# A change to a kernel

A Trainium2 kernel in raw Bass. Each change is traced through the code before it is run; then its result is given, and at the end why.

## The inputs

From the reference program:

~~~python
D_MODEL = 2048
BATCH = 1
SEQ = 256
DEPTH = 1
GRID_W = 64
CTX_LEN = 256
EPS = 1e-6
MLA_HEADS = 8
MLA_NOPE = 128
MLA_ROPE = 64
MLA_V = 128
MLA_Q_RANK = 512
MLA_KV_RANK = 512
MLA_SCALE = (MLA_NOPE + MLA_ROPE) ** -0.5
ROPE_BASE = 10000.0
NA_HEADS = 4
NA_HEAD_DIM = 128
NA_KH = 8
NA_KW = 16
NA_SCALE = NA_HEAD_DIM ** -0.5
FN_GROUPS = 4
FN_CH = 128
MLA_WIDTH = MLA_HEADS * MLA_V
NA_WIDTH = NA_HEADS * NA_HEAD_DIM
FN_WIDTH = FN_GROUPS * FN_CH
MIX_WIDTH = MLA_WIDTH + NA_WIDTH + FN_WIDTH
IN_SPLITS = (MLA_Q_RANK, MLA_KV_RANK, MLA_ROPE, NA_WIDTH, NA_WIDTH, NA_WIDTH, FN_WIDTH)
IN_COLS = sum(IN_SPLITS)
D_FF = 5632
CONV_W = 3
Q_BLOCK = 128
HEAD_DIM = 64
A_Q_HEADS = 16
A_KV_HEADS = 4
A_GROUP = A_Q_HEADS // A_KV_HEADS
WINDOW = 128
B_HEADS = 16
BLOCK = 128
D_FF_2 = ((8 * D_MODEL // 3 + 255) // 256) * 256
A_Q_W = A_Q_HEADS * HEAD_DIM
A_KV_W = A_KV_HEADS * HEAD_DIM
B_W = B_HEADS * HEAD_DIM
IN_WIDTH = sum(IN_SPLITS_2)
_drawn_inputs = setup_inputs
def setup_inputs(seed=0):
    out = dict(first_inputs(seed))
    for name, value in second_inputs(seed + 1).items():
        if name != "x":
            out[name + "_2"] = value
    return out
def setup_inputs(seed=0):
    import zlib
    import numpy as np
    out = dict(_drawn_inputs(seed))
    spreads = {}
    factors = {'g_attn': 7.577,
     'g_ffn': 3.292,
     'g_q': 8.0,
     'g_kv': 8.0,
     'na_rpb': 8.0,
     'conv_b': 4.058,
     'norm_mix_g_2': 5.144,
     'sink_logits_2': 17.777,
     'norm_ffn_g_2': 4.065,
     'norm_final_g_2': 7.653}
    for name, (base, spread) in spreads.items():
        noise = np.random.default_rng([zlib.crc32(name.encode()), seed]).standard_normal(out[name].shape)
        drawn = base * np.exp(spread * noise) if base else spread * noise
        out[name] = __import__('jax').numpy.asarray(drawn.astype(out[name].dtype))
    for name, factor in factors.items():
        out[name] = (out[name] * factor).astype(out[name].dtype)
    return out
~~~

## The kernel

This version passes the check below. Parts that the changes do not touch are left out, as marked.

~~~python
from contextlib import ExitStack
import numpy as np
import concourse.bass as bass
from concourse import mybir
F32 = mybir.dt.float32
F32R = mybir.dt.float32r
ALU = mybir.AluOpType
ACT = mybir.ActivationFunctionType
AX_X = mybir.AxisListType.X
P = 128
D = 2048
T = 256
KT = D // P
FF = 5632
FT = FF // P
R = 4
LEAD = R
CH = 1024
GW = 512
CPG = KT // 2
EPS = 1e-6
BIG = 1e30
MLA_H, NOPE, ROPE, VD, RANK = 8, 128, 64, 128, 512
RT = RANK // P
MLA_SCALE = (NOPE + ROPE) ** -0.5
NA_H, NA_ROWS, GRID_W, NA_KH, NA_KW = 4, 4, 64, 8, 16
NA_SCALE = 128 ** -0.5
FN_G = 4
# ... lines 29 to 33 left out
def _vec(name, n):
    VEC[name] = (VEC["_n"] if "_n" in VEC else 0, n)
    VEC["_n"] = VEC[name][0] + n
for _name, _n in (("c", KT), ("c_ctx", KT), ("b_mod", 6 * KT), ("g_attn", KT), ("g_ffn", KT),
                  ("g_q", RT), ("g_kv", RT), ("conv_w", 3 * 2 * FT), ("conv_b", 2 * FT),
                  ("g_final", KT), ("g_mix2", KT), ("g_ffn2", KT), ("g_final2", KT),
                  ("sink", 2 * A_H), ("eps", 1)):
    _vec(_name, _n)
NV = VEC["_n"]
STAGES = [("mod1", 8, CPG), ("cq", 1, CPG), ("ckv", 1, CPG), ("kr", 1, 2), ("qn", 1, CPG), ("kn", 1, CPG),
          ("vn", 1, CPG), ("f", 1, CPG), ("uq", 4, 2), ("ukv", 4, 2), ("out", 4, CPG),
          ("up", 22, CPG), ("down", 4, FT // 2),
          ("qa", 2, CPG), ("kva", 1, CPG), ("qkb", 4, CPG), ("vb", 2, CPG), ("gates", 8, CPG),
          ("bra", 4, 4), ("brb", 4, 4), ("out2", 4, CPG), ("up2", 22, CPG), ("down2", 4, FT // 2)]
BASE = {}
N_CHUNKS = 0
for _s, _g, _n in STAGES:
    BASE[_s] = N_CHUNKS
    N_CHUNKS += _g * _n
N_EXTRA = 4 * D // GW * CPG
EXTRA = {}
_pace = [t for _s, t in (("cq", 1.6), ("ckv", 3.2), ("kr", 6.4), ("qn", 1.6), ("kn", 3.2), ("vn", 3.2), ("f", 1.6))
         for _ in range(2 if _s == "kr" else CPG)]
_spare = 0.0
_left = 64
for _i in range(len(_pace) + 4):
    if _i >= 10 and _left:
        _spare += _pace[_i - 6] - 1
        _n = min(int(_spare), 3, _left)
        if _n:
            EXTRA[BASE["cq"] + _i] = _n
            _spare -= _n
            _left -= _n
assert _left == 0, _left
for _i in range(CPG):
    EXTRA[BASE["ukv"] + CPG // 2 + _i] = 2
for _i in range(16):
    EXTRA[BASE["out"] + 5 + _i * 3 // 2] = 1
IN_X = 10
TURN = 2 * CPG
UP_X = 8
for _j in range(UP_X):
    for _i in (2, 5, 8, 11):
        EXTRA[BASE["up"] + _j * TURN + _i] = 1
# ... lines 78 to 82 left out
    for _ in range(EXTRA.get(_c, 0)):
# ... lines 84 to 95 left out
for _s, _n in (("cq", 4), ("ckv", 8), ("kr", 2), ("qn", 4), ("kn", 8), ("uq", 12), ("ukv", 16),
               ("out", 16), ("up", 88), ("down", 16), ("qa", 8), ("kva", 2), ("qkb", 16),
               ("gates", 32), ("bra", 16), ("brb", 16), ("out2", 16), ("up2", 88), ("down2", 16)):
    SUMS[_s] = N_SUMS
    N_SUMS += _n
ROWS = {}
N_ROWS = 0
for _s, _n in (("vn", 4), ("f", 2), ("ukv", 16), ("kva", 2), ("vb", 4)):
    ROWS[_s] = N_ROWS
    N_ROWS += _n
NORM = {}
_t = 0
for _i, (_s, _n) in enumerate((("x", KT), ("ctx", KT), ("ckv", RT), ("cq", RT),
# ... lines 109 to 113 left out
def host_tables():
# ... lines 115 to 126 left out
    rope = np.zeros((P, 2 * T + P), f)
# ... lines 128 to 133 left out
    base = np.concatenate([np.eye(P, dtype=f), np.ones((P, P), f), pick], axis=1)
# ... lines 135 to 140 left out
    dft = np.concatenate([cl[:P], cl[P:], np.cos(angc) * ortho, -np.sin(angc) * ortho], axis=1).astype(f)
# ... lines 142 to 144 left out
    na_mask = np.where((col >= start) & (col < start + NA_KW), 0.0, -BIG).astype(f)
# ... lines 146 to 148 left out
    stick = np.concatenate([strict, np.zeros((P, P), f), strict, tri], axis=1)
# ... lines 150 to 152 left out
    return dict(base_tab=base, rope_tab=rope, dft_tab=dft, na_mask=na_mask, stick_tab=stick, dist_tab=dist)
def two_blocks(nc, xT, ctxT, vecs_d, w_mod, w_in, w_uq, w_ukv, rpb, w_fnet, w_out, w_up, w_down,
               w_in2, w_bra, w_brb, w_out2, w_up2, w_down2,
               base_tab, rope_tab, dft_tab, na_mask, stick_tab, dist_tab, outT):
    ctx = ExitStack()
    with ctx:
        def sem(name):
            return ctx.enter_context(nc.semaphore(name))
# ... lines 161 to 168 left out
        raw, _ = place("raw", [P, R, CH])
        hi, _ = place("hi", [P, R, CH], F32R)
        lo, _ = place("lo", [P, R, CH], F32R)
        x, _ = place("x", [P, KT, T])
        pair, _ = place("pair", [P, KT, 2, T], F32R)
        tmp, tmp_at = place("tmp", [P, 4, T])
        base, _ = place("base", [P, 2 * P + 2])
        ident, ones, pick = base[:, 0:P], base[:, P:2 * P], base[0:4, 2 * P:2 * P + 2]
        vecs, _ = place("vecs", [P, NV])
        mod, _ = place("mod", [P, 2, 6 * KT])
        csil, _ = place("csil", [P, KT, 2])
        csplit, _ = place("csplit", [P, KT, 4], F32R)
        gain, _ = place("gain", [P, 3, KT])
        std, _ = place("std", [P, T])
        rinv, _ = place("rinv", [P, 2, T])
        small, _ = place("small", [P, 8 * 24])
        rope, rope_at = place("rope", [P, 2 * T + P])
# ... lines 186 to 188 left out
        ctxpair, _ = place("ctxpair", [P, KT, 2, T], F32R, reg)
        cq, _ = place("cq", [P, RT, T], at=reg + 32 * K1)
        mrows, _ = place("mrows", [P, 2, GW], at=reg + 32 * K1)
        ckv, _ = place("ckv", [P, RT, 2, T], at=reg + 36 * K1)
        cqn, _ = place("cqn", [P, RT, 2, T], F32R, reg + 44 * K1)
        ckvn, _ = place("ckvn", [P, 2, RT, 2, T], F32R, reg + 52 * K1)
        kre, _ = place("kre", [P, 2, T], at=reg + 68 * K1)
        kro, _ = place("kro", [P, 2, T], at=reg + 70 * K1)
        qn, _ = place("qn", [P, NA_H, T], at=reg + 72 * K1)
        kn, _ = place("kn", [P, NA_H, 2, T], at=reg + 76 * K1)
        vn, _ = place("vn", [P, 4, GW], at=reg + 84 * K1)
        f_sb, _ = place("f_sb", [P, 2, GW], at=reg + 92 * K1)
        ctx_x, _ = place("ctx_x", [P, KT, T], at=reg + 76 * K1)
        dft, _ = place("dft", [P, 4 * T + 2 * P], at=reg)
        wfn, _ = place("wfn", [P, FN_G, P], at=reg + 5 * K1)
        uv, _ = place("uv", [P, FN_G, 2 * T], at=reg + 7 * K1)
        spec, _ = place("spec", [P, FN_G, T], at=reg + 15 * K1)
        knope, _ = place("knope", [P, MLA_H, 2, T], at=reg)
        v_sb, _ = place("v_sb", [P, 4, MLA_H * VD], at=reg + 16 * K1)
        qnope, _ = place("qnope", [P, MLA_H, T], at=reg + 32 * K1)
        qrope, _ = place("qrope", [P, MLA_H // 2, T], at=reg + 40 * K1)
        prob, _ = place("prob", [P, 2, 2, 2 * T], at=reg + 44 * K1)
        probT, _ = place("probT", [P, 2, 4, T], at=reg + 52 * K1)
        bias, _ = place("bias", [P, NA_H, 2, T], at=reg + 60 * K1)
        late, _ = place("late", [P, 6, GW], at=reg + 76 * K1)
        hid, _ = place("hid", [P, FT, 2, T], F32R, reg)
        sq_acc, _ = place("sq_acc", [P, 2, 2, T], at=reg + 88 * K1)
        sq_slot, _ = place("sq_slot", [P, 2, 2, T], at=reg + 92 * K1)
        gate, _ = place("gate", [P, 4, T], at=reg + 88 * K1)
        val, _ = place("val", [P, 4, T], at=reg + 92 * K1)
        qa, _ = place("qa", [P, PAIRS, T], at=reg)
        ka, _ = place("ka", [P, 2, T], at=reg + 8 * K1)
        va, _ = place("va", [P, 2, A_KV * HD], at=reg + 10 * K1)
        qkb, _ = place("qkb", [P, 2 * PAIRS, T], at=reg + 12 * K1)
        vb, _ = place("vb", [P, 2, B_H * HD], at=reg + 28 * K1)
        gates, _ = place("gates", [P, 2 * KT, T], at=reg + 36 * K1)
        W3 = 3 * P
        sa, _ = place("sa", [P, 2, 2, W3], at=reg + 68 * K1)
        saT, _ = place("saT", [P, 2, 2, W3], at=reg + 74 * K1)
        sp_, _ = place("sp_", [P, 2, 2, W3], at=reg + 80 * K1)
        zb, _ = place("zb", [P, 3, 2, W3], at=reg + 86 * K1)
        lnb, _ = place("lnb", [P, 2, W3], at=tmp_at)
        dist, _ = place("dist", [P, 2 * P], at=tmp_at + 3 * K1)
        stick, _ = place("stick", [P, 4 * P], at=rope_at)
        pair2, _ = place("pair2", [P, KT, 2, T], F32R, reg)
        ps = ctx.enter_context(nc.psum_tensor("ps", [P, 8, 512], F32))
        def vec(name, i=0, n=1, it=None, per=0):
            o = VEC[name][0] + i
            if it is None:
                return vecs[:, o:o + n]
            return vecs[:, bass.ds(it * per + o, n)]
        landed = [sem(f"landed{i}") for i in range(R)]
        s_x, s_ctx, s_vecs, s_tabs = sem("x_landed"), sem("ctx_landed"), sem("vecs_landed"), sem("tabs_landed")
        s_dft, s_bias, s_stick, s_dist = sem("dft_landed"), sem("bias_landed"), sem("stick_landed"), sem("dist_landed")
        mod_rows, mod_turned, hi_ready, lo_ready, weights_used = sem("mod_rows"), sem("mod_turned"), sem("hi_ready"), sem("lo_ready"), sem("weights_used")
        sums_ready, rows_copied = sem("sums_ready"), sem("rows_copied")
        late_zero = sem("late_zero")
        csplit_hi, csplit_lo = sem("csplit_hi"), sem("csplit_lo")
        extra_used, mod_sum, late_mod, x_again = sem("extra_used"), sem("mod_sum"), sem("late_mod"), sem("x_again")
        silu_c, mod_ready, gain_ready = sem("silu_c"), sem("mod_ready"), sem("gain_ready")
        sq_ready, sq_used, std_ready, rinv_ready = sem("sq_ready"), sem("sq_used"), sem("std_ready"), sem("rinv_ready")
        scaled, norm_hi, norm_lo = sem("scaled"), sem("norm_hi"), sem("norm_lo")
        zeroed = sem("zeroed")
        turned, rope_mul, roped = sem("turned"), sem("rope_mul"), sem("roped")
        uv_done, uv_copied, spec_done, spec_copied, fn_done = (sem("uv_done"), sem("uv_copied"), sem("spec_done"),
                                                              sem("spec_copied"), sem("fn_done"))
        o_hi, o_lo = sem("o_hi"), sem("o_lo")
        scores, biased, maxed, negmax = sem("scores"), sem("biased"), sem("maxed"), sem("negmax")
        exps, recips, probs = sem("exps"), sem("recips"), sem("probs")
        flipped, flips_copied, mixed = sem("flipped"), sem("flips_copied"), sem("mixed")
        bias_masked = sem("bias_masked")
        resid = sem("resid")
        centre, sides, silu_done, prod = sem("centre"), sem("sides"), sem("silu_done"), sem("prod")
        hid_hi, hid_lo = sem("hid_hi"), sem("hid_lo")
        tmp_read, qb_scaled, gated, merged = (sem("tmp_read"), sem("qb_scaled"),
                                                         sem("gated"), sem("merged"))
        m_hi, m_lo = sem("m_hi"), sem("m_lo")
        sw_scores, sw_biased, sw_max, sw_neg = sem("sw_scores"), sem("sw_biased"), sem("sw_max"), sem("sw_neg")
        sw_exps, sw_sum, sw_probs, sw_flip, sw_flipc = (sem("sw_exps"), sem("sw_sum"), sem("sw_probs"),
                                                       sem("sw_flip"), sem("sw_flipc"))
        sb_z, sb_zb, sb_ln, sb_sp, sb_suffix, sb_d, sb_a = (sem("sb_z"), sem("sb_zb"), sem("sb_ln"), sem("sb_sp"),
                                                           sem("sb_suffix"), sem("sb_d"), sem("sb_a"))
        sb_step = sem("sb_step")
        sq_piece, sq_added, sq_sum, mix_ms, x_between = (sem("sq_piece"), sem("sq_added"), sem("sq_sum"), sem("mix_ms"),
                                                         sem("x_between"))
        mixed2, o2_hi, o2_lo = sem("mixed2"), sem("o2_hi"), sem("o2_lo")
        stored = sem("stored")
        block = ctx.enter_context(nc.Block())
# ... lines 277 to 290 left out
        def slot(c):
            return position(c) % R
        def load(e, p, dst, src, it=None, per=0):
# ... lines 294 to 302 left out
            e.dma_start(dst, src).then_inc(landed[p % R], 16)
# ... lines 304 to 307 left out
        def pieces(c, *parts):
            r = raw[:, slot(c), :]
            ds = [p[:, c % R, :] for p in parts]
            if BASE["kr"] <= c < BASE["kr"] + 2:
                src = r[:, 0:CH // 2].rearrange("p (k n) -> p k n", n=ROPE)
                ds = [d.rearrange("p (k j n) -> p k j n", j=2, n=ROPE) for d in ds]
                return [[d[:, :, j] for d in ds] + [src] for j in range(2)]
            if BASE["uq"] <= c < BASE["ukv"]:
                n = 2 * 2 * (NOPE + ROPE)
                src = r[:, 0:n].rearrange("p (k m n) -> p k m n", k=2, m=2)
# ... lines 318 to 325 left out
        def split_hi(e, a, b, it=None, per=0):
            for c in range(a, min(b, N_CHUNKS)):
                e.wait_ge(landed[slot(c)], plus(16 * (position(c) // R + 1), it, 16 * loads_per(c, per) // R))
                if c >= R:
                    e.wait_ge(weights_used, plus(c - R + 1, it, per))
# ... lines 331 to 346 left out
        def accumulate(e, a, b, it=None):
            for i in range(a, b):
# ... lines 349 to 352 left out
                for k in range(2):
# ... lines 354 to 357 left out
                    if kt == 0 and g < 12:
                        if 8 <= g < IN_X:
                            e.wait_ge(mod_sum, 1)
                        e.tensor_scalar(acc, w, c, None, ALU.mult).then_inc(extra_used, 1)
# ... lines 362 to 365 left out
        def late_sums(e, a, b, bank):
# ... lines 367 to 372 left out
            r.then_inc(mod_sum, 1)
        def late_bias(e, n, a, b, bank):
            e.wait_ge(mod_sum, n)
# ... lines 376 to 378 left out
        def group(e, c0, n_chunks, kpc, w, jobs, it=None, per=0, need=None):
            for ch in range(n_chunks):
# ... lines 381 to 388 left out
                last.then_inc(weights_used, 1)
# ... lines 390 to 403 left out
        def _(e):
# ... lines 405 to 414 left out
            for c in range(8 * CPG):
# ... lines 416 to 418 left out
                if c == 6:
                    e.dma_start(x[:], xT.rearrange("(t p) n -> p t n", p=P)).then_inc(s_x, 16)
# ... lines 421 to 458 left out
            with e.Fori(0, 4) as j:
                for g in range(2):
                    stream(w_in2, "gates", 4608 + g * GW, g, j, 2 * CPG, 2 * GW)
            for g in range(4):
                stream(w_bra, "bra", g * GW, g, chunks=4)
            for g in range(4):
                stream(w_brb, "brb", g * GW, g, chunks=4)
            with e.Fori(0, 2) as j:
                for g in range(2):
                    stream(w_out2, "out2", g * GW, g, j, 2 * CPG, 2 * GW)
            ffn_stream(w_up2, w_down2, "up2", "down2")
            ov = outT.rearrange("(t p) n -> p t n", p=P)
            for i in range(4):
# ... lines 472 to 496 stand in the diff
                e.wait_ge(norm_lo, sum(NORM[q][3] for q in PAIRED if NORM[q][2] < idx))
            for s in range(n // 2):
                if s0 + s >= 2:
                    e.wait_ge(sq_used, s0 + s - 1)
                e.activation(tmp[:, 2 * ((s0 + s) % 2):2 * ((s0 + s) % 2) + 2, :], src(2 * s), ACT.Square)\
                    .then_inc(sq_ready, 1)
        def squares_root(e, name):
            t0, s0, idx, n = NORM[name]
            e.wait_ge(sq_used, s0 + n // 2)
            if idx >= 1:
                e.wait_ge(rinv_ready, idx)
            e.activation(std[:], ps[:, STAT[name], 0:T], ACT.Sqrt, bias=vec("eps"), scale=1.0 / (n * P))\
                .then_inc(std_ready, 1)
        STAT = {"x": 2, "ctx": 3, "cq": 5, "ckv": 5, "ffn": 0, "fin": 0, "mix2": 1, "ffn2": 0, "fin2": 0}
        def stats(e, name):
            t0, s0, idx, n = NORM[name]
            for s in range(n // 2):
                e.wait_ge(sq_ready, s0 + s + 1)
                for k in range(2):
                    last = e.matmul(ps[:, STAT[name], 0:T], ones, tmp[:, 2 * ((s0 + s) % 2) + k, :],
                                    start=(s == 0 and k == 0), stop=(s == n // 2 - 1 and k == 1))
                last.then_inc(sq_used, 1)
        SQ = {"x": 0, "ctx": 8, "ckv": 16, "ffn": 20, "fin": 28, "ffn2": 44, "fin2": 52}
        def square(e, n, src, scale=None):
            if n >= 2:
                e.wait_ge(sq_added, n - 1)
            if scale is None:
                e.activation(sq_slot[:, n % 2], src, ACT.Square).then_inc(sq_piece, 1)
            else:
                e.activation(sq_slot[:, n % 2, 0], src[:, 0], ACT.Square, scale=scale[:, 0:1])
                e.activation(sq_slot[:, n % 2, 1], src[:, 1], ACT.Square, scale=scale[:, 1:2]).then_inc(sq_piece, 1)
# ... lines 528 to 539 left out
        def root(e, name):
            t0, s0, idx, n = NORM[name]
            e.wait_ge(sq_sum, {"x": 1, "ctx": 2, "ffn": 4, "fin": 5, "ffn2": 7, "fin2": 8}[name])
            if idx >= 1:
                e.wait_ge(rinv_ready, idx)
            e.activation(std[:], ps[:, STAT[name], 0:T], ACT.Sqrt, bias=vec("eps"), scale=1.0 / (n * P))\
                .then_inc(std_ready, 1)
        def inv_rms(e, name, slot=0):
            idx = NORM[name][2]
            e.wait_ge(std_ready, idx + 1)
            e.reciprocal(rinv[:, slot, :], std[:]).then_inc(rinv_ready, 1)
            e.wait_ge(rinv_ready, idx + 1)
        def norm_scale(e, name, t, src, g, slot=0, out=None):
            n = NORM[name][0] + t
            if out is None:
                out = tmp[:, t % 4, :]
            e.scalar_tensor_tensor(out=out, in0=src, scalar=g, in1=rinv[:, slot, :], op0=ALU.mult, op1=ALU.mult)\
                .then_inc(scaled, 1)
        PAIRED = {}
        _n = 0
# ... lines 560 to 563 left out
        def next_split(e, name, t, split):
            if name in AFTER_NORM and t >= 5 and t % 2:
                c = BASE[AFTER_NORM[name]] + LEAD + (t - 5) // 2
                split(e, c, c + (1 if t < KT - 1 else 3))
        def norm_hi_part(e, name, dst, shift=None, tiles=None):
            for t in range(NORM[name][3]) if tiles is None else tiles:
                if t:
                    next_split(e, name, t - 1, split_hi)
                e.wait_ge(scaled, NORM[name][0] + t + 1)
                b = 0.0 if shift is None else shift(t)
                e.activation(dst(t)[:, 0, :], tmp[:, t % 4, :], ACT.Copy if shift is None else ACT.Identity, bias=b)\
                    .then_inc(norm_hi, 1)
            next_split(e, name, NORM[name][3] - 1, split_hi)
        def norm_lo_part(e, name, t, dst, shift=None):
            e.wait_ge(norm_hi, PAIRED[name] + t + 1)
            h = dst(t)[:, 0, :].bitcast(F32)
            if shift is None:
                e.tensor_tensor(dst(t)[:, 1, :], tmp[:, t % 4, :], h, ALU.subtract).then_inc(norm_lo, 1)
            else:
                e.scalar_tensor_tensor(out=dst(t)[:, 1, :], in0=tmp[:, t % 4, :], scalar=shift(t), in1=h,
                                       op0=ALU.add, op1=ALU.subtract).then_inc(norm_lo, 1)
        def norm_apply(e, name, src, g, dst, shift=None, slot=0, a=0, n=None):
            n = NORM[name][3] if n is None else n
            for t in range(a, n + 2):
                if t < n:
                    if t >= 4:
                        e.wait_ge(norm_lo, PAIRED[name] + t - 3)
                    norm_scale(e, name, t, src(t), g(t), slot)
                if t >= a + 2:
                    norm_lo_part(e, name, t - 2, dst, shift)
                    next_split(e, name, t - 2, split_lo)
        SH1, SC1, GT1, SH2, SC2, GT2 = (KT * i for i in range(6))
        def modv(which, off, t, n=1):
            return mod[:, which, off + t:off + t + n]
        SRC = {
            "x": (lambda t: x[:, t, :], lambda t: gain[:, 0, t:t + 1], lambda t: pair[:, t], lambda t: modv(0, SH1, t)),
            "ctx": (lambda t: ctx_x[:, t, :], lambda t: gain[:, 1, t:t + 1], lambda t: ctxpair[:, t],
                    lambda t: modv(1, SH1, t)),
            "cq": (lambda t: cq[:, t, :], lambda t: vec("g_q", t), lambda t: cqn[:, t], None),
            "ffn": (lambda t: x[:, t, :], lambda t: gain[:, 2, t:t + 1], lambda t: pair[:, t], lambda t: modv(0, SH2, t)),
            "mix2": (lambda t: x[:, t, :], lambda t: vec("g_mix2", t), lambda t: pair[:, t], None),
            "ffn2": (lambda t: x[:, t, :], lambda t: vec("g_ffn2", t), lambda t: pair[:, t], None),
        }
# ... lines 607 to 612 stand in the diff
            for v, name in enumerate(("c", "c_ctx")):
                e.activation(csil[:, :, v], vec(name, 0, KT), ACT.Silu).then_inc(silu_c, 1)
            e.wait_ge(silu_c, 2)
            e.activation(csplit[:, :, 0:2], csil[:], ACT.Copy).then_inc(csplit_hi, 1)
            split_hi(e, 0, LEAD)
            for g in range(8):
                for i in range(CPG):
                    split_hi(e, LEAD + g * CPG + i, LEAD + g * CPG + i + 1)
                    if g in (1, 3):
                        if i == 0:
                            e.wait_ge(s_x if g == 1 else s_ctx, 16)
                        square(e, SQ["x" if g == 1 else "ctx"] + i, (x if g == 1 else ctx_x)[:, 2 * i:2 * i + 2, :])
                e.wait_ge(weights_used, (g + 1) * CPG)
                if g >= 2:
                    e.wait_ge(mod_turned, g - 1)
                e.activation(mrows[0:4, g % 2, :], ps[0:4, g % 2, :], ACT.Copy).then_inc(mod_rows, 1)
                if g >= 5:
                    norm_hi_part(e, "x", SRC["x"][2], SRC["x"][3], range(4 * (g - 5), 4 * (g - 4)))
                if g == 2:
                    root(e, "x")
                if g == 4:
                    root(e, "ctx")
            norm_hi_part(e, "x", SRC["x"][2], SRC["x"][3], range(12, KT))
            e_ctx = NORM["ctx"][0]
            for i in range(CPG):
                split_hi(e, BASE["cq"] + LEAD + i, BASE["cq"] + LEAD + i + 1)
                for t in (2 * i, 2 * i + 1):
                    e.wait_ge(scaled, e_ctx + t + 1)
                    e.activation(ctxpair[:, t, 0, :], tmp[:, t % 4, :], ACT.Identity, bias=modv(1, SH1, t))\
                        .then_inc(norm_hi, 1)
            def upto(a, stage, n):
                b = BASE[stage] + n + LEAD
                split_hi(e, a, b)
                return b
# ... lines 647 to 653 left out
            e.wait_ge(rinv_ready, NORM["ckv"][2])
            e.activation(rinv[:].rearrange("p s t -> p (s t)"), ps[:, STAT["ckv"], :], ACT.Sqrt, bias=vec("eps"),
                         scale=1.0 / RANK).then_inc(std_ready, 1)
            at = upto(at, "kr", 1)
            for t in range(RT):
                e.wait_ge(scaled, NORM["ckv"][0] + t + 1)
                e.activation(ckvn[:, :, t, 0, :], tmp[:, 2 * (t % 2):2 * (t % 2) + 2, :], ACT.Copy).then_inc(norm_hi, 1)
# ... lines 661 to 664 left out
            norm_hi_part(e, "cq", SRC["cq"][2])
# ... lines 666 to 668 left out
            e.wait_ge(weights_used, BASE["vn"] + CPG)
# ... lines 670 to 672 left out
            e.wait_ge(weights_used, BASE["f"] + CPG)
# ... lines 674 to 682 left out
            for g in range(4):
                e.wait_ge(weights_used, BASE["ukv"] + 2 * (g + 1))
# ... lines 685 to 688 left out
            for i in range(HEADS + 2):
# ... lines 690 to 698 left out
                if i < HEADS:
                    for t in range(2):
# ... lines 701 to 704 left out
                        src = ps[:, 2 * (i % 2) + t, :] if i < MLA_H else prob[:, i % 2, t, :]
# ... lines 706 to 737 left out
            def ffn(s_up, s_down, n_ffn, conv):
                b = BASE[s_up]
                def turn(j, j0):
                    b = BASE[s_up] + TURN * j0
                    def centre_tap(group, buf, m):
                        e.activation(buf[:, m, :], tmp[:, m, :], ACT.Identity,
                                     bias=vec("conv_b", FT * group + m + 4 * j0, 1, j, 4),
# ... lines 745 to 749 left out
                    for m in range(4):
# ... lines 751 to 755 left out
                        else:
                            e.activation(gate[:, m, :], tmp[:, m, :], ACT.Silu).then_inc(silu_done, 1)
# ... lines 758 to 774 left out
            e.activation(std[:], rinv[:, 1, :], ACT.Sqrt, bias=vec("eps")).then_inc(std_ready, 1)
            norm_hi_part(e, "mix2", SRC["mix2"][2])
            for g in range(2):
                for m in range(4):
                    e.wait_ge(sums_ready, SUMS["qa"] + 4 * g + m + 1)
                    e.activation(qa[:, 4 * g + m, :], tmp[:, m, :], ACT.Copy, scale=HD ** -0.5).then_inc(tmp_read, 1)
# ... lines 781 to 785 left out
            e.wait_ge(weights_used, BASE["kva"] + CPG)
# ... lines 787 to 793 left out
            for g in range(2):
                b = BASE["vb"] + g * CPG + LEAD
                split_hi(e, b, b + CPG)
                e.wait_ge(weights_used, BASE["vb"] + (g + 1) * CPG)
# ... lines 798 to 800 left out
            with e.Fori(0, 4) as j:
                for g in range(2):
                    split_hi(e, b + g * CPG, b + (g + 1) * CPG, j, 2 * CPG)
                    for m in range(4):
                        e.wait_ge(sums_ready, plus(SUMS["gates"] + 4 * g + m + 1, j, 8))
                        e.activation(gates[:, bass.ds(j * 8 + 4 * g + m, 1), :].rearrange("p a t -> p (a t)"),
                                     tmp[:, m, :], ACT.Sigmoid).then_inc(tmp_read, 1)
            e.wait_ge(tmp_read, 8 + 2 * KT)
            e.dma_start(dist[:], dist_tab).then_inc(s_dist, 16)
            e.preload_act_table_set("natural_log_exp_and_others")
            for i in range(PAIRS + 2):
                if i < PAIRS:
# ... lines 813 to 819 left out
                    e.activation(lnb[:], lnb[:], ACT.Ln, bias=1.0).then_inc(sb_ln, 1)
# ... lines 821 to 828 left out
                if i < PAIRS:
# ... lines 830 to 832 left out
                    for h in range(2):
                        for b_ in range(2):
                            q = slice(0, P) if b_ == 0 else slice(P, W3)
                            k = 2 * h + b_
                            e.activation(sa[:, i % 2, h, q], sa[:, i % 2, h, q], ACT.Exp,
                                         bias=small[:, 136 + k:137 + k],
# ... lines 839 to 848 left out
            for g in range(4):
                b = BASE["brb"] + g * 4 + LEAD
                split_hi(e, b, b + 4)
                for m in range(4):
                    t = 4 * g + m
                    e.wait_ge(merged, t + 1)
                    e.activation(pair2[:, t, 0, :], gates[:, t, :], ACT.Copy).then_inc(m_hi, 1)
            onto_x(BASE["out2"] + LEAD, "out2", CPG, resid_squares("out2", SQ["ffn2"]))
            root(e, "ffn2")
            norm_hi_part(e, "ffn2", SRC["ffn2"][2])
# ... lines 859 to 861 left out
        @block.vector
        def _(e):
# ... lines 864 to 868 left out
            for g in range(8):
                for i in range(4 if g else 0, CPG):
                    split_lo(e, LEAD + g * CPG + i, LEAD + g * CPG + i + 1)
                    if g in (1, 3):
                        add_square(e, SQ["x" if g == 1 else "ctx"] + i, tmp[:, 0:2, :], i == 0)
                if g == 3:
                    inv_rms(e, "x", 0)
                if g == 5:
                    inv_rms(e, "ctx", 1)
# ... lines 878 to 884 stand in the diff
                        if g in (0, 2):
                            add_square(e, SQ["x" if g == 0 else "ctx"] + i, tmp[:, 0:2, :], i == 0)
                e.wait_ge(mod_turned, g + 1)
                o = (KT + 4 * g) % (2 * KT)
                e.tensor_tensor(mod[:, :, o:o + 4], ps[:, 4 + g % 2, 0:8].rearrange("p (m v) -> p v m", v=2),
                                vec("b_mod", o, 4).unsqueeze(1).to_broadcast([P, 2, 4]), ALU.add)\
                    .then_inc(mod_ready, 1)
                if g == 3:
                    e.wait_ge(mod_ready, 4)
                    for w in range(2):
                        e.scalar_tensor_tensor(out=gain[:, w, :], in0=mod[:, w, SC1:SC1 + KT], scalar=1.0,
                                               in1=vec("g_attn", 0, KT), op0=ALU.add, op1=ALU.mult)\
                            .then_inc(gain_ready, 1)
# ... lines 898 to 910 stand in the diff
                b = BASE[stage] + n + LEAD
                split_lo(e, a, b)
                return b
            def sum_out(bank, out):
                e.tensor_reduce(out, ps[:, bank, :].rearrange("p (s t) -> p t s", s=2), AX_X, ALU.add)\
                    .then_inc(sums_ready, 1)
            at = BASE["cq"] + LEAD + CPG
            e.wait_ge(weights_used, BASE["cq"] + CPG)
            for m in range(4):
                sum_out(m, cq[:, m, :])
            at = upto(at, "ckv", CPG - 1)
            e.wait_ge(weights_used, BASE["ckv"] + CPG)
# ... lines 923 to 930 left out
            e.reciprocal(rinv[:], rinv[:]).then_inc(rinv_ready, 1)
            e.wait_ge(rinv_ready, NORM["ckv"][2] + 1)
            for t in range(RT + 1):
                if t < RT:
                    if t >= 2:
                        e.wait_ge(norm_lo, PAIRED["ckv"] + t - 1)
                    e.scalar_tensor_tensor(out=tmp[:, 2 * (t % 2):2 * (t % 2) + 2, :], in0=ckv[:, t],
                                           scalar=vec("g_kv", t), in1=rinv[:], op0=ALU.mult, op1=ALU.mult)\
                        .then_inc(scaled, 1)
                if t:
                    u = t - 1
                    e.wait_ge(norm_hi, PAIRED["ckv"] + u + 1)
                    e.tensor_tensor(ckvn[:, :, u, 1, :], tmp[:, 2 * (u % 2):2 * (u % 2) + 2, :],
                                    ckvn[:, :, u, 0, :].bitcast(F32), ALU.subtract).then_inc(norm_lo, 1)
            e.wait_ge(weights_used, BASE["kr"] + 2)
            e.wait_ge(s_tabs, 32)
            e.wait_ge(zeroed, 2)
# ... lines 948 to 951 left out
            e.tensor_copy(kre[0:64, 1, :], qn[0:64, 0, :]).then_inc(roped, 1)
            e.tensor_copy(kro[64:P, 1, :], qn[64:P, 0, :]).then_inc(roped, 1)
# ... lines 954 to 957 left out
            e.tensor_tensor(qn[:, 1, :], qn[:, 3, :], cos, ALU.mult).then_inc(rope_mul, 1)
            e.tensor_tensor(qn[:, 2, :], ps[:, 7, 0:T], sin, ALU.mult).then_inc(rope_mul, 1)
            e.wait_ge(rope_mul, 2)
            e.tensor_tensor(kre[0:64, 0, :], qn[0:64, 1, :], qn[0:64, 2, :], ALU.add).then_inc(roped, 1)
            e.tensor_tensor(kro[64:P, 0, :], qn[64:P, 1, :], qn[64:P, 2, :], ALU.add).then_inc(roped, 1)
            e.wait_ge(roped, 4)
            at = upto(at, "qn", CPG - 1)
            e.wait_ge(weights_used, BASE["qn"] + CPG)
# ... lines 966 to 968 left out
            e.wait_ge(weights_used, BASE["kn"] + CPG)
# ... lines 970 to 974 left out
            for g in range(4):
                e.wait_ge(weights_used, BASE["uq"] + 2 * (g + 1))
# ... lines 977 to 982 left out
            for g in range(4):
# ... lines 984 to 986 left out
                e.tensor_tensor(tmp[:, g % 2, :], ps[:, g, 0:T], sin, ALU.mult).then_inc(rope_mul, 1)
                e.tensor_tensor(qrope[:, g, :], qrope[:, g, :], cos, ALU.mult).then_inc(roped, 1)
                e.wait_ge(rope_mul, 3 + g)
                e.wait_ge(roped, 5 + 2 * g)
                e.tensor_tensor(qrope[:, g, :], qrope[:, g, :], tmp[:, g % 2, :], ALU.add).then_inc(roped, 1)
# ... lines 992 to 998 left out
            for g in range(4):
                e.wait_ge(weights_used, BASE["ukv"] + 2 * (g + 1))
# ... lines 1001 to 1004 left out
            for i in range(HEADS + 2):
                if i == 1:
                    e.wait_ge(s_bias, 16 * NA_ROWS)
                    e.wait_ge(s_dft, 48)
# ... lines 1009 to 1012 left out
                if i < HEADS:
                    for t in range(2):
                        n = 2 * i + t
                        e.wait_ge(scores, n + 1)
                        if i >= MLA_H:
# ... lines 1018 to 1024 left out
                            e.tensor_scalar(pb[:, T:2 * T], bk[:, T:2 * T], NA_SCALE, None, ALU.mult).then_inc(biased, 1)
# ... lines 1026 to 1031 left out
                        e.tensor_scalar(small[:, 24 + n:25 + n], small[:, n:n + 1],
                                        -(MLA_SCALE if i < MLA_H else 1.0), None, ALU.mult).then_inc(negmax, 1)
# ... lines 1034 to 1038 left out
                if i < HEADS:
                    for t in range(2):
# ... lines 1041 to 1045 left out
                        e.tensor_scalar(pb, pb, small[:, 72 + n:73 + n], None, ALU.mult).then_inc(probs, 1)
            late_bias(e, 2, 8, IN_X, 4)
            def residual(stage, g, gt, it=None, per_t=0, tiles=range(4)):
                for m in tiles:
# ... lines 1050 to 1057 left out
                    e.scalar_tensor_tensor(out=xt, in0=tmp[:, m, :], scalar=1.0 if gv is None else gv, in1=xt,
                                           op0=ALU.mult, op1=ALU.add).then_inc(resid, 1)
            def onto_x(at, stage, size, gt, end, squared):
                b = BASE[stage]
                for g in range(4):
# ... lines 1063 to 1065 left out
                    e.wait_ge(weights_used, b + (g + 1) * size)
                    if stage == "out" and g == 0:
                        e.wait_ge(x_again, 16)
# ... lines 1069 to 1085 left out
            e.memset(late[:, 0:4, :], 0.0).then_inc(late_zero, 1)
            e.wait_ge(late_zero, 1)
# ... lines 1088 to 1090 left out
            e.scalar_tensor_tensor(out=gain[:, 2, :], in0=mod[:, 0, SC2:SC2 + KT], scalar=1.0,
                                   in1=vec("g_ffn", 0, KT), op0=ALU.add, op1=ALU.mult).then_inc(gain_ready, 1)
            e.wait_ge(gain_ready, 3)
            inv_rms(e, "ffn")
            norm_apply(e, "ffn", *SRC["ffn"])
            def ffn(s_up, s_down, n_ffn, conv, gt, then):
                u = SUMS[s_up]
                def turn(j, j0):
                    b = BASE[s_up] + TURN * j0
                    def taps(group, buf, m):
                        e.wait_ge(centre, plus(4 * group + m + 1 + 8 * j0, j, 8))
                        e.scalar_tensor_tensor(out=buf[:, m, 1:T], in0=tmp[:, m, 0:T - 1],
                                               scalar=vec("conv_w", FT * group + m + 4 * j0, 1, j, 4),
                                               in1=buf[:, m, 1:T], op0=ALU.mult, op1=ALU.add).then_inc(sides, 1)
# ... lines 1105 to 1109 left out
                    def product(m):
# ... lines 1111 to 1116 left out
                        e.tensor_tensor(val[:, m, :], val[:, m, :] if conv else tmp[:, m, :], gate[:, m, :],
                                        ALU.mult).then_inc(prod, 1)
# ... lines 1119 to 1123 left out
                    e.wait_ge(weights_used, plus(b + CPG, j, 2 * CPG))
# ... lines 1125 to 1133 left out
                    e.wait_ge(weights_used, plus(b + 2 * CPG, j, 2 * CPG))
# ... lines 1135 to 1156 left out
            e.tensor_tensor(rinv[:, 1, :], rinv[:, 0, :], rinv[:, 0, :], ALU.mult).then_inc(mix_ms, 1)
            e.wait_ge(mix_ms, 1)
            e.wait_ge(sq_sum, 6)
            e.scalar_tensor_tensor(out=rinv[:, 1, :], in0=ps[:, STAT["mix2"], 0:T], scalar=1.0 / D, in1=rinv[:, 1, :],
                                   op0=ALU.mult, op1=ALU.mult).then_inc(mix_ms, 1)
            def block1_out(t):
                e.scalar_tensor_tensor(out=x[:, t, :], in0=x[:, t, :], scalar=vec("g_final", t), in1=rinv[:, 0, :],
                                       op0=ALU.mult, op1=ALU.mult).then_inc(x_between, 1)
# ... lines 1165 to 1167 left out
            for t in range(KT + 2):
                if t + 4 < KT:
                    block1_out(t + 4)
                if t < KT:
                    if t >= 4:
                        e.wait_ge(norm_lo, PAIRED["mix2"] + t - 3)
# ... lines 1174 to 1178 left out
            for g in range(2):
# ... lines 1180 to 1182 left out
                e.wait_ge(weights_used, BASE["qa"] + (g + 1) * CPG)
# ... lines 1184 to 1189 left out
            e.wait_ge(weights_used, BASE["kva"] + CPG)
# ... lines 1191 to 1193 left out
            with e.Fori(0, 2) as j:
                for g in range(2):
                    split_lo(e, b + LEAD + g * CPG, b + LEAD + (g + 1) * CPG, j, 2 * CPG)
                    e.wait_ge(weights_used, plus(b + (g + 1) * CPG, j, 2 * CPG))
# ... lines 1198 to 1203 left out
            with e.Fori(0, 4) as j:
                for g in range(2):
                    split_lo(e, b + LEAD + g * CPG, b + LEAD + (g + 1) * CPG, j, 2 * CPG)
                    e.wait_ge(weights_used, plus(b + (g + 1) * CPG, j, 2 * CPG))
# ... lines 1208 to 1210 left out
            e.wait_ge(tmp_read, 8 + 2 * KT)
            e.wait_ge(s_dist, 16)
            e.wait_ge(s_stick, 16)
            for i in range(PAIRS + 2):
                if i < PAIRS:
# ... lines 1216 to 1218 left out
                    for h in range(2):
                        s = -SLOPES[2 * i + h]
                        o = sa[:, i % 2, h]
                        e.scalar_tensor_tensor(out=o[:, 0:P], in0=dist[:, P:2 * P], scalar=s, in1=ps[:, h, 0:P],
                                               op0=ALU.mult, op1=ALU.add).then_inc(sw_biased, 1)
# ... lines 1224 to 1657 left out
def lay_out(inputs):
# ... lines 1659 to 1680 left out
    out = dict(
        xT=np.ascontiguousarray(g["x"][0].T), ctxT=np.ascontiguousarray(g["ctx"][0].T), vecs=vecs,
        w_mod=g["w_mod"][0], w_in=g["w_in"][0], w_uq=g["w_uq"][0], w_ukv=g["w_ukv"][0], rpb=toeplitz(g["na_rpb"][0]),
        w_fnet=g["w_fnet"][0], w_out=g["w_out"][0], w_up=g["w_up"][0], w_down=g["w_down"][0],
# ... lines 1685 to 1702 left out
~~~

## The check

Each version is built for the chip and then run in the instruction-level simulator with its race detector on. The run must end, and the outputs must be finite and agree with the reference within bounds. A version can fail by a data race, a semaphore race, a deadlock, NaN or inf, wrong values, a read of memory that it has not written, or a refusal by the build. The simulator fills memory that was never written with NaN and refuses most reads of bytes that still belong to an earlier tile.

## Change 1, to the kernel above

~~~diff
--- before.py
+++ after.py
@@ -472,25 +472,6 @@
                 e.wait_ge(scaled, NORM["fin2"][0] + 4 * (i + 1))
                 e.dma_start(ov[:, 4 * i:4 * i + 4, :], x[:, 4 * i:4 * i + 4, :]).then_inc(stored, 16)
             e.wait_ge(stored, 64)
-        @block.gpsimd
-        def _(e):
-            e.dma_start(base[:], base_tab).then_inc(s_tabs, 16)
-            e.dma_start(rope[:], rope_tab).then_inc(s_tabs, 16)
-            e.memset(kre[64:P, :, :], 0.0).then_inc(zeroed, 1)
-            e.memset(kro[0:64, :, :], 0.0).then_inc(zeroed, 1)
-            e.wait_ge(weights_used, BASE["f"])
-            e.dma_start(dft[:], dft_tab).then_inc(s_dft, 16)
-            e.dma_start(wfn[:], w_fnet.rearrange("g c d -> c g d")).then_inc(s_dft, 16)
-            e.wait_ge(weights_used, BASE["out"])
-            e.dma_start(tmp[:, 3, 0:GRID_W], na_mask).then_inc(s_dft, 16)
-            for r in range(NA_ROWS):
-                a0 = NA_KH - 1 - r
-                src = rpb[:, :, a0:a0 + NA_ROWS, :].rearrange("w h a c -> w h (a c)")
-                e.dma_start(bias[(r % 2) * GRID_W:(r % 2 + 1) * GRID_W, :, r // 2, :], src).then_inc(s_bias, 16)
-            e.wait_ge(mod_sum, 2)
-            e.dma_start(x[:], xT.rearrange("(t p) n -> p t n", p=P)).then_inc(x_again, 16)
-            e.wait_ge(weights_used, BASE["gates"])
-            e.dma_start(stick[:], stick_tab).then_inc(s_stick, 16)
         def squares(e, name, src, bank_free=None):
             t0, s0, idx, n = NORM[name]
             if name not in ("x", "ctx"):
@@ -607,6 +588,33 @@
         def sq_src(v):
             return lambda t: v[:, t:t + 2, :]
         RES = {"out": 0, "down": 16, "out2": 32, "down2": 48}
+        @block.gpsimd
+        def _(e):
+            e.dma_start(base[:], base_tab).then_inc(s_tabs, 16)
+            e.dma_start(rope[:], rope_tab).then_inc(s_tabs, 16)
+            e.memset(kre[64:P, :, :], 0.0).then_inc(zeroed, 1)
+            e.memset(kro[0:64, :, :], 0.0).then_inc(zeroed, 1)
+            e.wait_ge(gain_ready, 2)
+            e.wait_ge(rinv_ready, 2)
+            for name, slot in (("x", 0), ("ctx", 1)):
+                src, g, _, _ = SRC[name]
+                for t in range(KT):
+                    if name == "ctx" or t >= 4:
+                        e.wait_ge(norm_lo, PAIRED[name] + (t - 3 if t >= 4 else 0))
+                    norm_scale(e, name, t, src(t), g(t), slot)
+            e.wait_ge(weights_used, BASE["f"])
+            e.dma_start(dft[:], dft_tab).then_inc(s_dft, 16)
+            e.dma_start(wfn[:], w_fnet.rearrange("g c d -> c g d")).then_inc(s_dft, 16)
+            e.wait_ge(weights_used, BASE["out"])
+            e.dma_start(tmp[:, 3, 0:GRID_W], na_mask).then_inc(s_dft, 16)
+            for r in range(NA_ROWS):
+                a0 = NA_KH - 1 - r
+                src = rpb[:, :, a0:a0 + NA_ROWS, :].rearrange("w h a c -> w h (a c)")
+                e.dma_start(bias[(r % 2) * GRID_W:(r % 2 + 1) * GRID_W, :, r // 2, :], src).then_inc(s_bias, 16)
+            e.wait_ge(mod_sum, 2)
+            e.dma_start(x[:], xT.rearrange("(t p) n -> p t n", p=P)).then_inc(x_again, 16)
+            e.wait_ge(weights_used, BASE["gates"])
+            e.dma_start(stick[:], stick_tab).then_inc(s_stick, 16)
         @block.scalar
         def _(e):
             e.wait_ge(s_vecs, 16)
@@ -878,7 +886,8 @@
                 if g >= 5:
                     e.wait_ge(mod_ready, g)
                     e.wait_ge(gain_ready, 2)
-                    norm_apply(e, "x", *SRC["x"], a=4 * (g - 5), n=4 * (g - 4))
+                    for t in range(4 * (g - 5), 4 * (g - 4)):
+                        norm_lo_part(e, "x", t, SRC["x"][2], SRC["x"][3])
                 if g < 7:
                     for i in range(4):
                         split_lo(e, LEAD + (g + 1) * CPG + i, LEAD + (g + 1) * CPG + i + 1)
@@ -898,13 +907,11 @@
             e.wait_ge(mod_ready, 8)
             e.wait_ge(gain_ready, 2)
             src, g_, dst, shift = SRC["x"]
-            norm_apply(e, "x", src, g_, dst, shift, a=12)
+            for t in range(12, KT):
+                norm_lo_part(e, "x", t, dst, shift)
             src, g_, dst, shift = SRC["ctx"]
             for i in range(CPG):
                 split_lo(e, BASE["cq"] + LEAD + i, BASE["cq"] + LEAD + i + 1)
-                for t in (2 * i, 2 * i + 1):
-                    e.wait_ge(norm_lo, PAIRED["ctx"] + t - 3)
-                    norm_scale(e, "ctx", t, src(t), g_(t), 1)
                 for t in (2 * i, 2 * i + 1):
                     norm_lo_part(e, "ctx", t, dst, shift)
             def upto(a, stage, n):
~~~

### Trace

1. Hunks in order.
- Hunk 1 removes the Pool block from its old place.
- Hunk 2 puts it back after `SRC`. It adds waits `gain_ready` 2 and `rinv_ready` 2, then 32 `norm_scale` calls that read `x`, `ctx_x`, `gain[:, 0/1]` and `rinv[:, 0/1]`, write `tmp[:, t % 4]` and increment `scaled`.
- Hunk 3, Vector at g >= 5: `norm_apply` for x becomes only `norm_lo_part`.
- Hunk 4, the Vector tail: x tiles 12 to 15 get lo parts only. In the ctx loop the `norm_lo` wait and `norm_scale` go.

2. Names. `SRC`, `norm_scale`, `PAIRED` and `NORM` are bound before the new block. Inside it `slot`, `src` and `g` are locals, and `norm_scale` never calls the outer `slot(c)`. The old DMA lines are unchanged in text and order.

3. Operand legality. `scalar_tensor_tensor` on Pool takes fp32 operands, all in SBUF: `x`, `gain`, `rinv`, `tmp`. No PSUM operand appears, so the rule that GpSimd has no PSUM access is kept. The Trainium skill does not say whether Pool accepts this particular opcode. That remains a modest risk.

4. Are the inputs written before Pool reads them? `rinv_ready` 2 comes from `inv_rms(e, "ctx", 1)` at Vector g=5. It waits on `std_ready` 2, which ACT's `root` signals after its `s_x` and `s_ctx` waits. That covers `x`, `ctx_x` and both `rinv` slots. `gain_ready` 2 covers both gain rows. The square sums that used `tmp[:, 0:2]` precede `sq_sum` 2, which `root` awaits.

5. `tmp` slot reuse. Pool x t=4 waits for `norm_lo` 1, meaning tile 0's lo is finished, and that lo waited for tile 0's hi. At t=15 it waits for 12, so tile 11 is finished. ctx t=0 waits for `PAIRED["ctx"]`, that is 16 with x before ctx, so slot 0 is free of x tile 12. ctx t=15 waits for 28. Each overwrite is covered by a wait of its own.

6. Mixed incrementers of `scaled`. Pool makes increments 1 to 32 and Vector makes the ckv ones. Vector reaches ckv only after lo of ctx tile 15, which needs its hi, which needs `scaled` 32. The counts cannot mix. The same chain puts ACT's later write of `rinv[:]` after all Pool reads, since ACT itself waited for the 32nd.

7. Deadlock? At g=5 Vector runs `inv_rms` ctx before the lo parts. Pool then scales tiles 0 to 3, ACT at its g=5 makes hi 0 to 3, and Vector makes lo. Pool t=4 to 7 run ahead on lo 1 to 4. ACT at g=6 consumes them. At the tail, ACT hi 12 to 15 feed Vector lo 12 to 15. No circle shows. The dropped `next_split` matters only if x is in `AFTER_NORM`, whose lines are left out. ACT and Vector both split cq chunks explicitly in their ctx loops, which would be double work if x were listed.

8. What else went with Vector's `norm_scale`? The wait `e.wait_ge(mod_ready, g)` stood before it, and Vector's program order put each `scaled` increment behind the earlier writes of `mod`. ACT's hi part reads `mod` through `b = 0.0 if shift is None else shift(t)`, with `modv(0, SH1, t)` as bias, yet its only wait is `e.wait_ge(scaled, ...)`. Does `scaled` still imply that `mod` is written?

9. Who writes which columns: `o = (KT + 4 * g) % (2 * KT)`. At g=4, o=0; g=5, o=4; g=6, o=8; g=7, o=12. In each Vector iteration this write comes after the x part (at g >= 5) and after the next four `split_lo` calls (at g < 7), behind `wait_ge(mod_turned, g + 1)`.

10. Tiles 0 to 3. The g=4 write precedes `inv_rms` ctx on Vector's in-order queue, and that instruction follows `mod_ready` waits only loosely, but its own increment comes later in the queue. There is no strong finding here.

11. Tiles 4 to 7, ACT at g=6. `mod` columns 4 to 7 come from the Vector g=5 write. Pool's `scaled` 5 needs `norm_lo` 1, and `scaled` 8 needs `norm_lo` 4. Vector makes both in iteration g=5, ahead of that iteration's `mod` write. So `scaled` 5 to 8 carry no knowledge of the write.

12. Could another ACT wait supply the order? At g=6 ACT waits for `weights_used` 56 and `mod_turned` 5. PE's chunks 48 to 55 need lo from Vector: iteration g=5 splits 48 to 51 in its first loop and 52 to 55 in the `if g < 7` loop, both before the g=5 `mod` write. `mod_turned` 5 concerns g=4 and is PE's signal, not Vector's. Nothing on ACT asks for `mod_ready` 6. PE's own waits are left out. A bank-reuse wait for turning g=5 into bank 5 would need only the g=3 read (`mod_ready` 4).

13. The last piece is clearer. After the g loop ACT runs `norm_hi_part(..., range(12, KT))`, reading `mod` columns 12 to 15, which Vector writes at g=7 behind `mod_turned` 8. `scaled` 13 needs only `norm_lo` 9 and `scaled` 16 only 12, all from Vector's g=7 lo parts of tiles 8 to 11, again before that write. ACT's last other wait is `mod_turned` 6 at g=7. Vector's `wait_ge(mod_ready, 8)` after the loop used to guard `norm_scale` of tiles 12 on; now it guards only Vector's lo part. ACT's read and Vector's write of the same `mod` bytes have no chain between them.

14. ctx biases `modv(1, SH1, t)`: Pool's ctx scales wait for `norm_lo` 16, which Vector signals after `mod_ready` 8. Those reads are ordered.

15. Weighing. The forecast is a data race on `mod` between ACT's bias read and Vector's `tensor_tensor`, for x tiles 4 to 15. The missing order holds on every schedule, so a race detector would report it. A read of `mod` before it is written would need ACT to win the timing, which is possible near tile 12 but ranks lower. A build refusal of the Pool opcode is a smaller alternative.

Verdict before the run: it fails with a data race (chance of passing: 6 in 100).

### Result

The version was refused by the build.

~~~text
ValueError: I-2416: Engine Pool is invalid for TensorScalarPtr instruction. Must be DVE. A scalar_tensor_tensor runs only on the Vector engine (DVE), and the compiler refuses the program. Use nc.vector.scalar_tensor_tensor
  line 1707, in kernel: two_blocks(nc, *args)
  line 591, in two_blocks: @block.gpsimd
  line 604, in _: norm_scale(e, name, t, src(t), g(t), slot)
  line 537, in norm_scale: e.scalar_tensor_tensor(out=out, in0=src, scalar=g, in1=rinv[:, slot, :], op0=ALU.mult, op1=ALU.mult)\
~~~

## Trying a fix

The build refuses `norm_scale` as called from the new Pool block: its `e.scalar_tensor_tensor`, at line 537, becomes a TensorScalarPtr instruction, and the message allows that form only on DVE. The call `norm_scale(e, name, t, src(t), g(t), slot)` at line 604 set it off. Keeping the scaling on Pool needs another form: two `tensor_tensor` products, first by the broadcast gain, then by `rinv`, with a semaphore wait between them because the second reads the first's result. `norm_scale` itself stays, since Vector's `norm_apply` uses it. A second fault waits behind the refusal: deciding steps 11 and 13 hold. ACT's bias columns need `mod_ready` g at g = 5 to 7 and 8 for tiles 12 to 15, so ACT must wait for these counts itself.

~~~diff
--- before.py
+++ after.py
@@ -249,4 +249,5 @@
         sq_ready, sq_used, std_ready, rinv_ready = sem("sq_ready"), sem("sq_used"), sem("std_ready"), sem("rinv_ready")
         scaled, norm_hi, norm_lo = sem("scaled"), sem("norm_hi"), sem("norm_lo")
+        gained = sem("gained")
         zeroed = sem("zeroed")
         turned, rope_mul, roped = sem("turned"), sem("rope_mul"), sem("roped")
@@ -602,5 +603,7 @@
                     if name == "ctx" or t >= 4:
                         e.wait_ge(norm_lo, PAIRED[name] + (t - 3 if t >= 4 else 0))
-                    norm_scale(e, name, t, src(t), g(t), slot)
+                    e.tensor_tensor(tmp[:, t % 4, :], src(t), g(t).to_broadcast([P, T]), ALU.mult).then_inc(gained, 1)
+                    e.wait_ge(gained, KT * slot + t + 1)
+                    e.tensor_tensor(tmp[:, t % 4, :], tmp[:, t % 4, :], rinv[:, slot, :], ALU.mult).then_inc(scaled, 1)
             e.wait_ge(weights_used, BASE["f"])
             e.dma_start(dft[:], dft_tab).then_inc(s_dft, 16)
@@ -636,4 +639,5 @@
                 e.activation(mrows[0:4, g % 2, :], ps[0:4, g % 2, :], ACT.Copy).then_inc(mod_rows, 1)
                 if g >= 5:
+                    e.wait_ge(mod_ready, g)
                     norm_hi_part(e, "x", SRC["x"][2], SRC["x"][3], range(4 * (g - 5), 4 * (g - 4)))
                 if g == 2:
@@ -641,4 +645,5 @@
                 if g == 4:
                     root(e, "ctx")
+            e.wait_ge(mod_ready, 8)
             norm_hi_part(e, "x", SRC["x"][2], SRC["x"][3], range(12, KT))
             e_ctx = NORM["ctx"][0]
~~~

Pool now issues only plain products on SBUF operands, in the original multiplication order, and `gained` counts 1 to 32. The waits on `mod_ready` restore the order that `scaled` used to carry, and each asks for a Vector write that needs no later ACT work, so no circle is expected. Left risks are the broadcast operand's acceptance on Pool, the one added semaphore, and users of `tmp` in left-out lines. These look small against the two cured faults. Chance of passing: 84 in 100.

The patched version failed with a data race.

~~~text
RaceCondition: Serialization hazard (Pool instruction with Q7 core 0 writing SBUF partitions 64-79 then Pool instruction with Q7 core 4 writing SBUF partitions 64-79): the earlier instruction is Pool instruction #7 and engine Pool is only synchronized with Pool instructions through #4 when the current instruction issues; two Q7 cores both reading, or both writing, the same 16 SBUF partitions at the same time can corrupt data and hang the Pool engine (seen on trn2 hardware). Make the Pool engine wait for the earlier instruction's completion before it issues the current one.
Earlier instruction:
I-2412 :  PL Memset out=[dt.float32@kre_71_set+32768:[[512, 64], [1, 512]]] mode=Const constant=0  update:S[zeroed]++1
Current instruction:
[cut]
~~~

### A second try, on top of the first

The first refusal is gone, and a fault it hid now shows. The earlier instruction, I-2412, is Pool's `e.memset(kre[64:P, :, :], 0.0)`. Its operand starts at partition 64, so core 0 writes partitions 64 to 79. The current instruction's text is cut, but core 4 writing partitions 64 to 79 fits a 128-partition operand starting at 0: likely the first `tensor_tensor` into `tmp`. The new loop's waits, `gain_ready` 2 and `rinv_ready` 2, say nothing of the memsets, and program order does not hold one Q7 core back for another. The change set this off by putting full-width Pool compute behind them. A repair must have Pool wait for `zeroed` 2, which covers both memsets. They touch disjoint partitions, 64 to 127 and 0 to 63, so none is needed between them.

~~~diff
--- before.py
+++ after.py
@@ -596,4 +596,5 @@
             e.memset(kre[64:P, :, :], 0.0).then_inc(zeroed, 1)
             e.memset(kro[0:64, :, :], 0.0).then_inc(zeroed, 1)
+            e.wait_ge(zeroed, 2)
             e.wait_ge(gain_ready, 2)
             e.wait_ge(rinv_ready, 2)
~~~

`zeroed` reaches 2 only when both memsets are complete, and they depend on nothing, so the wait cannot block. All later Pool compute starts at partition 0 over 128 partitions, so each core keeps its own 16. The `mod` waits have not been exercised to the end yet. What remains is a hidden race on `tmp` or `mod` through left-out lines, judged a smaller risk. Chance of passing: 84 in 100.

The patched version passed the check.

The run confirms that the build accepts both products on Pool and that the race detector finds no race; it does not prove the `mod_ready` waits alone, and the patched version was not run on a chip. The patch cures the faults. The scaling stays on Pool, split in two; given up is the fused instruction and any overlap of the memsets with the first product. Of `zeroed` 2, the kro memset's share is extra order, since its cores keep their own partitions. Both products start at partition 0, so each core reads back what it wrote itself; no run shows whether the `gained` wait between them is needed. The first try also said that ACT needs `mod_ready` at g = 5. That one wait is extra order: Pool's `rinv_ready` 2 comes from a Vector instruction queued after the g=4 write of `mod`. The waits at g = 6 and 7 and before tiles 12 to 15 are the ones that steps 11, 13 and 15 call for.

## Why change 1 failed

The rule that decides the case is the build's: a `scalar_tensor_tensor` runs on the Vector engine alone, whatever its operands and waits. In the passing kernel the helper was called from `norm_apply`, the ctx loop and other loops in `@block.vector`, so the engine of the caller protected it.

The runs showed a second fault. In a Pool compute instruction the Q7 cores are counted from the start partition of the operand, and program order does not hold one core back for another. Two instructions with different start partitions can therefore put two cores on the same 16 partitions, and where both read or both write them Pool has to wait for the earlier one's completion. Before the change Pool's compute was the two memsets, on disjoint halves, so it needed no such wait.

On a chip. The build refuses this version, so no program exists and nothing reaches a chip.

The trace in hindsight. Step 3 met the exact instruction and called it "a modest risk". Step 15 then ranked it below a race, although a refusal by the build comes before any race can be seen. The printed code gave the hint: every visible `scalar_tensor_tensor` belonged to the Vector block or to helpers it called, and the change was the first to issue one on Pool, whose old block held only DMAs, memsets and waits.

The trace also never compared the new instructions with the memsets above them in the Pool block, one of which starts at partition 64.

Steps 11 and 13 hold, but no run showed that race by itself.

To carry over. When a helper moves to another engine's block, check each opcode it issues against what the build accepts on that engine before tracing semaphores; `scalar_tensor_tensor` is refused on Pool. On Pool, also compare the start partitions of compute instructions that have no wait for completion between them, and wait where two cores would share partitions. When a producer moves off a queue, list also the waits that its place in that queue gave to other readers, as with `mod_ready` here.
